# A change to a kernel

A Trainium2 kernel in raw Bass. Each change is traced through the code before it is run; then its result is given, and at the end why.

## The inputs

From the reference program:

~~~python
D_MODEL = 1024
BATCH = 1
SEQ = 2048
DEPTH = 1
D_MIX = D_MODEL
D_MLSTM = D_MIX // 2
N_MLSTM_HEADS = 4
MLSTM_HEAD_DIM = D_MLSTM // N_MLSTM_HEADS
D_CONV = D_MIX - D_MLSTM
CONV_WIDTH = 3
CHUNK = 64
FORGET_BIAS_LO = 3.0
FORGET_BIAS_HI = 6.0
N_GROUPS = 4
EXPERTS_PER_GROUP = 8
N_EXPERTS = N_GROUPS * EXPERTS_PER_GROUP
TOP_K = 2
D_FF_EXPERT = D_MODEL // 2
MOE_BLOCK = 128
RMS_EPS = 1e-6
F_OFF = 4 * D_MLSTM + N_MLSTM_HEADS
D_PROJ = 4 * D_MLSTM + 2 * N_MLSTM_HEADS + 3 * D_CONV
SPLIT_POINTS = (
    D_MLSTM,
    2 * D_MLSTM,
    3 * D_MLSTM,
    4 * D_MLSTM,
    4 * D_MLSTM + N_MLSTM_HEADS,
    4 * D_MLSTM + 2 * N_MLSTM_HEADS,
    4 * D_MLSTM + 2 * N_MLSTM_HEADS + D_CONV,
    4 * D_MLSTM + 2 * N_MLSTM_HEADS + 2 * D_CONV,
)
kernel_name = "hymba_mlstm_shortconv_hmoe_block"
_drawn_inputs = setup_inputs
def setup_inputs(seed: int = 0) -> dict:
    key = jax.random.key(seed)
    ks = jax.random.split(key, 16)
    nrm = jax.random.normal
    x = nrm(ks[0], (BATCH, SEQ, D_MODEL), jnp.float32)
    norm_mix = 1.0 + 0.02 * nrm(ks[1], (DEPTH, D_MODEL), jnp.float32)
    w_in = nrm(ks[2], (DEPTH, D_MODEL, D_PROJ), jnp.float32) * (D_MODEL ** -0.5)
    b_in = 0.01 * nrm(ks[3], (DEPTH, D_PROJ), jnp.float32)
    b_in = b_in.at[:, F_OFF:F_OFF + N_MLSTM_HEADS].add(
        jnp.linspace(FORGET_BIAS_LO, FORGET_BIAS_HI, N_MLSTM_HEADS, dtype=jnp.float32))
    conv_w = nrm(ks[4], (DEPTH, CONV_WIDTH, D_CONV), jnp.float32) * (CONV_WIDTH ** -0.5)
    w_out = nrm(ks[5], (DEPTH, D_MIX, D_MODEL), jnp.float32) * (D_MIX ** -0.5)
    norm_ffn = 1.0 + 0.02 * nrm(ks[6], (DEPTH, D_MODEL), jnp.float32)
    w_group = nrm(ks[7], (DEPTH, D_MODEL, N_GROUPS), jnp.float32) * (D_MODEL ** -0.5)
    b_group = 0.01 * nrm(ks[8], (DEPTH, N_GROUPS), jnp.float32)
    w_expert = nrm(ks[9], (DEPTH, D_MODEL, N_EXPERTS), jnp.float32) * (D_MODEL ** -0.5)
    b_expert = 0.01 * nrm(ks[10], (DEPTH, N_EXPERTS), jnp.float32)
    w_gate = nrm(ks[11], (DEPTH, N_EXPERTS, D_MODEL, D_FF_EXPERT), jnp.float32) * (D_MODEL ** -0.5)
    w_up = nrm(ks[12], (DEPTH, N_EXPERTS, D_MODEL, D_FF_EXPERT), jnp.float32) * (D_MODEL ** -0.5)
    w_down = nrm(ks[13], (DEPTH, N_EXPERTS, D_FF_EXPERT, D_MODEL), jnp.float32) * (D_FF_EXPERT ** -0.5)
    norm_final = 1.0 + 0.02 * nrm(ks[14], (D_MODEL,), jnp.float32)
    return {
        'x': x, 'norm_mix': norm_mix, 'w_in': w_in, 'b_in': b_in, 'conv_w': conv_w,
        'w_out': w_out, 'norm_ffn': norm_ffn, 'w_group': w_group, 'b_group': b_group,
        'w_expert': w_expert, 'b_expert': b_expert, 'w_gate': w_gate, 'w_up': w_up,
        'w_down': w_down, 'norm_final': norm_final,
    }
def setup_inputs(seed=0):
    import zlib
    import numpy as np
    out = dict(_drawn_inputs(seed))
    spreads = {}
    factors = {'b_group': 6.146, 'b_expert': 4.629, 'norm_final': 8.26, 'norm_ffn': 2.729}
    for name, (base, spread) in spreads.items():
        noise = np.random.default_rng([zlib.crc32(name.encode()), seed]).standard_normal(out[name].shape)
        drawn = base * np.exp(spread * noise) if base else spread * noise
        out[name] = jnp.asarray(drawn.astype(out[name].dtype))
    for name, factor in factors.items():
        out[name] = (out[name] * factor).astype(out[name].dtype)
    return out
~~~

## The kernel

This version passes the check below. Parts that the changes do not touch are left out, as marked.

~~~python
from contextlib import ExitStack
import concourse.bass as bass
from concourse import mybir
P = 128
F32 = mybir.dt.float32
I32 = mybir.dt.int32
ALU = mybir.AluOpType
ACT = mybir.ActivationFunctionType
AX = mybir.AxisListType
H = 4
CW = 3
NG, EG = 4, 8
CAP = 160
EPS = 1e-6
NEG = -1e30
def build(nc, x, xT_d, w_slots, channel_d, bias_d, w_out, w_router, late_d, w_gu, w_dn, out):
    _, S, D = x.shape
    NE, FF = w_gu.shape[0], w_dn.shape[1] * 256
    DM = D // 2
    DH = DM // H
    KT = D // P
    NTILE = S // P
    CT = 4
    TB = CT * P
    NB = S // TB
    MT = DM // P
    FT = FF // P
    GATES = 4 * DM
    CONV = GATES + 2 * H
    WC = 256
    WG = WC + 2 * H
    SLOTS_B = 14
    E1 = DH + 1
    OVMAX = (2 * S) // CAP
    NW = NE + OVMAX
    NSLOT = (NW + 1) * CAP
    R1 = CAP - P
    TQ = P // R1
    TC = D // TQ
    NR = NG + NE
    QS = float(DH) ** -0.5
# ... lines 42 to 44 left out
    hn2_d = nc.dram_tensor("hn2_rows", (S, D), F32, kind="Internal").ap()
    x2_d = nc.dram_tensor("x2_rows", (S, D), F32, kind="Internal").ap()
    slot_d = nc.dram_tensor("slot_token", (NSLOT, 1), I32, kind="Internal").ap()
    y_d = nc.dram_tensor("y_rows", (NSLOT, D), F32, kind="Internal").ap()
    with ExitStack() as ctx:
        sems = {}
        def S_(name):
            if name not in sems:
                sems[name] = ctx.enter_context(nc.semaphore(name))
            return sems[name]
        def sb(name, shape, dt=F32):
            return ctx.enter_context(nc.sbuf_tensor(name, shape, dt))
        PROJ = ctx.enter_context(nc.psum_tensor("ps_proj", [P, 2, 512], F32))
        SC = ctx.enter_context(nc.psum_tensor("ps_scores", [P, 512], F32))
        RB = ctx.enter_context(nc.psum_tensor("ps_rows", [P, 512], F32))
        NUM = ctx.enter_context(nc.psum_tensor("ps_num", [P, 2, 512], F32))
        STA = ctx.enter_context(nc.psum_tensor("ps_state", [P, 2, 512], F32))
        NBANK = [SC, RB]
        NCOL = KT + 5 * MT + CW * MT
# ... lines 64 to 71 left out
        gffn, gfin, brt = late[:, 0:D], late[:, D:2 * D], late[:, 2 * D:2 * D + NR]
        wrt = sb("wrt", [P, KT, NR])
        wo = sb("wo", [P, KT, D])
        ident = sb("ident", [P, P])
# ... lines 76 to 110 left out
        hn2 = [sb(f"hn2_{i}", [P, D]) for i in range(2)]
        rows = [buf[0:H, j * TB:(j + 1) * TB] for buf in (*x2, *hn2) for j in range(2)]
        hn2T = sb("hn2T", [P, KT, P])
        lg = sb("lg", [P, NTILE, NR])
        NWS = KT // 2
# ... lines 116 to 163 left out
        NU = len(uses)
        NUD = sum(u[1] == "D" for u in uses)
        NUA = NU - NUD
        number = {(u[0], u[2]): n for n, u in enumerate(uses)}
        def emptied(n):
            e = uses[n][1]
            before = sum(u[1] == e for u in uses[:n + 1])
            return (S_("bank_emptied_dve"), before, NUD) if e == "D" else (S_("bank_emptied_act"), before, NUA)
# ... lines 172 to 174 left out
        NCONST = 2
        OG = 5
        assert w_slots.shape[0] == SLOTS_B
        def slot_weights(n, k, c, w):
            per = WG if n == OG else WC
            return ww[n % 2][:, k * per + c:k * per + c + w]
        def own_instruction(eng):
            eng.sem_inc(S_("waits_done"), 1)
        def x2f(g):
            return hn2[g % 2][:]
        block = ctx.enter_context(nc.Block())
        @block.sync
        def _(sp):
            def load_x(b, t):
                row = (b * CT + t) * P
                if not isinstance(b, int):
                    row = nc.s_assert_within(row, TB, S - P)
                sp.dma_start(xin[t][:], xd[bass.ds(row, P)]).then_inc(S_(f"x_loaded{t}"), 16)
            def load_xT(b, half):
                col = b * TB
                if not isinstance(b, int):
                    col = nc.s_assert_within(col, TB, S - TB)
                src = xT_d[4 * half * P:4 * (half + 1) * P, bass.ds(col, TB)]
                sp.dma_start(hnT[:, 4 * half:4 * half + 4, :], src.rearrange("(k p) t -> p k t", p=P)
                             ).then_inc(S_(f"xT_loaded{half}"), 16)
            def load_xres(b, t):
                sp.dma_start(xres[t % 2][:], xd[bass.ds((b * CT + t) * P, P)]).then_inc(
                    S_(f"xres_loaded{t % 2}"), 16)
            def load_w(n):
                w = KT * (WG if n == OG else WC)
                sp.dma_start(ww[n % 2][:, 0:w], w_slots[n, :, 0:w]).then_inc(S_(f"w_loaded{n % 2}"), 16)
# ... lines 206 to 211 left out
            sp.dma_start(bias[:], bias_d.partition_broadcast(P)).then_inc(S_("biases_loaded"), 16)
            sp.dma_start(wo[:], w_out.rearrange("p (k n) -> p k n", k=KT)).then_inc(S_("wo_loaded"), 16)
            with sp.Fori(0, NB) as b:
                for n in range(2, SLOTS_B):
# ... lines 216 to 238 left out
            def expert_weights(e, first, k):
                for j in range(NWS):
                    if not first:
                        sp.wait_ge(S_("wgu_used"), (k - 1) * NWS + j + 1)
                    sp.dma_start(wgu[j], w_gu[bass.ds(e, 1), j].rearrange("o p n -> p (o n)")).then_inc(
                        S_(f"wgu_loaded{j}"), 16)
                for j in range(2):
                    if not first:
                        sp.wait_ge(S_("wd_used"), (k - 1) * 2 + j + 1)
                    sp.dma_start(wdh[j], w_dn[bass.ds(e, 1), j].rearrange("o p n -> p (o n)")).then_inc(
                        S_(f"wd_loaded{j}"), 16)
            sp.wait_ge(S_("logits_emptied"), NTILE)
            expert_weights(0, True, 0)
            sp.wait_ge(S_("routed"), 1)
# ... lines 253 to 257 left out
            for g in range(NTILE):
                if g < 2:
                    sp.wait_ge(S_(f"x2_stored{0}"), 16 * NTILE // 2)
                    sp.wait_ge(S_(f"x2_stored{1}"), 16 * NTILE // 2)
                if g >= 2:
                    sp.wait_ge(S_("moe_added"), g - 1)
# ... lines 264 to 272 left out
            for i in range(2):
                sp.wait_ge(S_(f"out_stored{i}"), 16 * NTILE // 2)
        @block.tensor
        def _(pe):
            def bank_free(b, n):
                if n == 0:
                    s, k, per = emptied(NU - 1)
                    pe.wait_ge(s, b * per)
                    pe.wait_ge(S_("bank_emptied_act"), b * NUA)
                elif n == 1:
                    pe.wait_ge(S_("bank_emptied_dve"), b * NUD)
                else:
                    s, k, per = emptied(n - 2)
                    pe.wait_ge(s, b * per + k)
            def w_here(b, n):
                pe.wait_ge(S_(f"w_loaded{n % 2}"), (b * (SLOTS_B // 2) + n // 2 + 1) * 16)
            def channels_out(b, kind, m, slot, first):
                n = number[(kind, m)]
                if first:
                    w_here(b, slot)
                bank_free(b, n)
                c = (m % 2) * P
                for k in range(KT):
                    if n == 0:
                        pe.wait_ge(S_("hnT_ready"), b * KT + k + 1)
                    mm = pe.matmul(PROJ[:, n % 2, :], slot_weights(slot, k, c, P), hnT[:, k, :],
                                   start=(k == 0), stop=(k == KT - 1))
                mm.then_inc(S_("proj_done"), 1)
            def tokens_out(b, kind, s, t, slot, first):
                n = number[(kind, (s, t))]
                if first:
                    w_here(b, slot)
                bank_free(b, n)
                w = WG if slot == OG else WC
                for k in range(KT):
                    mm = pe.matmul(PROJ[:, n % 2, 0:w], hnT[:, k, t * P:(t + 1) * P], slot_weights(slot, k, 0, w),
                                   start=(k == 0), stop=(k == KT - 1))
                mm.then_inc(S_("proj_done"), 1)
            def norm_rows(b):
                pe.wait_ge(S_("rdiag_ready"), b + 1)
                pe.matmul(RB[:], ones[:], zz[:], start=True, stop=True
                          ).then_inc(S_("norm_rows_done"), 1)
            pe.wait_ge(S_("masks_ready"), 1)
            norm_rows(0)
            with pe.Fori(0, NB) as b:
                for kind, base in (("q", 0), ("k", 2)):
                    for m in range(H):
                        channels_out(b, kind, m, base + m // 2, m % 2 == 0)
                for s in range(2):
                    for t in range(CT):
                        tokens_out(b, "o", s, t, 4 + s, t == 0)
                for t in range(CT):
                    tokens_out(b, "v", 0, t, 6, t == 0)
                pe.wait_ge(S_("gates_ready"), (b + 1) * CT)
                for j, bank in enumerate((SC, RB)):
                    for t in range(CT):
                        mm = pe.transpose(bank[0:H, t * P:(t + 1) * P], gt[:, t, j * H:(j + 1) * H], ident[:])
                    mm.then_inc(S_("gateT_done"), 1)
                for t in range(CT):
                    tokens_out(b, "v", 1, t, 7, t == 0)
                pe.wait_ge(S_("logits_emptied"), b * CT)
                pe.wait_ge(S_("rows_a_ready"), b + 1)
                pe.wait_ge(S_("rows_exp_ready"), 2 * (b + 1))
                pe.wait_ge(S_("diag_ready"), b + 1)
                own_instruction(pe)
                for j, r in enumerate((2, 5, 6)):
                    for c in range(CT):
                        o = (j * CT + c) * H
                        pe.transpose(STA[:, 0, o:o + H], rows[r][:, c * P:(c + 1) * P], ident[0:H, 0:H])
                o = 3 * CT * H
                pe.matmul(STA[:, 0, o:o + 2 * CT * H], ones[0:H, :], dg[:].rearrange("h a c g -> h (a c g)"),
                          start=True, stop=True).then_inc(S_("cols_done"), 1)
                conv = [(k, 2 * s + i, 8 + 3 * s + j, i == 0) for s in range(2)
                        for j, k in enumerate(("cc", "cx", "cb")) for i in range(2)]
                def conv_products(i):
                    kind, m, slot, first = conv[i]
                    channels_out(b, kind, m, slot, first)
                for c in range(CT):
                    q = b * CT + c
# ... lines 352 to 372 left out
                    if c == 0:
                        pe.wait_ge(S_("hn2T_ready"), b * 2 * CT)
                    else:
                        pe.wait_ge(S_("yn_ready"), q)
                    for h in range(H):
                        o = NUM[:, h // 2, (h % 2) * E1:(h % 2 + 1) * E1]
                        pe.matmul(o, arg[:, h, :], vx[:, c, h, :], start=True, stop=False)
                        mm = pe.matmul(o, qw[:, h, :], cst[:, h, :], start=False, stop=True)
                    mm.then_inc(S_("num_done"), 1)
                    pe.wait_ge(S_("kw_ready"), q + 1)
                    for h in range(H):
                        o = STA[:, h // 2, (h % 2) * E1:(h % 2 + 1) * E1]
                        mm = pe.matmul(o, kw[:, h, :], vx[:, c, h, :], start=True, stop=True)
                    mm.then_inc(S_("update_done"), 1)
                    conv_products(3 * c + 1)
                    pe.wait_ge(S_("yn_ready"), q + 1)
                    for h in range(H):
                        mm = pe.transpose(RB[:, h * P:(h + 1) * P], yn[:, h * P:(h + 1) * P], ident[:])
                    mm.then_inc(S_("ynT_done"), 1)
                    conv_products(3 * c + 2)
                def router_turn(t):
                    g = b * CT + t
                    pe.wait_ge(S_("hn2_ready"), g + 1)
                    for half in range(2):
                        if t > 0:
                            pe.wait_ge(S_("hn2T_ready"), 2 * (g - 1) + half + 1)
                        for i in range(4):
                            k = 4 * half + i
                            mm = pe.transpose(NUM[:, half, i * P:(i + 1) * P], hn2[t % 2][:, k * P:(k + 1) * P],
                                              ident[:])
                        mm.then_inc(S_("hn2T_done"), 1)
                def router_logits(t):
                    g = b * CT + t
                    pe.wait_ge(S_("hn2T_ready"), 2 * g + 2)
                    if t > 0:
                        pe.wait_ge(S_("logits_emptied"), g)
                    for k in range(KT):
                        mm = pe.matmul(STA[:, 0, 0:NR], hn2T[:, k, :], wrt[:, k, :], start=(k == 0),
                                       stop=(k == KT - 1))
                    mm.then_inc(S_("logits_done"), 1)
                pe.wait_ge(S_("wo_loaded"), 16)
                pe.wait_ge(S_("consts_loaded"), 16 * NCONST)
                s, k_, per = emptied(number[("cb", MT - 1)])
                pe.wait_ge(s, b * per + k_)
                pe.wait_ge(S_("state_ready"), (b + 1) * CT + 1)
                pe.wait_ge(S_("yT_ready"), (b + 1) * CT)
                for t in range(CT):
                    for half in range(2):
                        n = number[("w", (t, half))]
                        bank_free(b, n)
                        for k in range(KT):
                            mm = pe.matmul(PROJ[:, n % 2, :], yT[:, k, t * P:(t + 1) * P],
                                           wo[:, k, half * 512:(half + 1) * 512], start=(k == 0), stop=(k == KT - 1))
                        mm.then_inc(S_("proj_done"), 1)
                        if t > 0:
                            if half == 0:
                                router_turn(t - 1)
                            else:
                                router_logits(t - 1)
                    if t == 1:
                        with pe.If(b < NB - 1):
                            norm_rows(b + 1)
                router_turn(CT - 1)
                router_logits(CT - 1)
            mask = routing1[:, 0:NTILE * NE]
            pe.wait_ge(S_("mask_ready"), 1)
            pe.matmul(SC[:], upper[:], mask, start=True, stop=True)
            pe.matmul(RB[:], ones[:], mask, start=True, stop=True).then_inc(S_("ranks_done"), 1)
            GU = [PROJ[:, 0, :], PROJ[:, 1, :], SC[:], RB[:]]
            YM = [STA[:, 1, :], NUM[:, 0, :]]
            YT = NUM[:, 1, 0:TC]
            def x_transposes(k):
                pe.wait_ge(S_("x_gathered"), (k + 1) * 16)
                for half in range(2):
                    for i in range(4):
                        kt = 4 * half + i
                        mm = pe.transpose(NUM[:, half, i * P:(i + 1) * P], xg[:, kt * P:(kt + 1) * P], ident[:])
                    mm.then_inc(S_("xT_done"), 1)
                pe.wait_ge(S_("x4_gathered"), (k + 1) * 16)
                for c in range(TC // P):
                    mm = pe.transpose(STA[:, 0, c * P:(c + 1) * P], xg4[:, c * P:(c + 1) * P], ident[:])
                mm.then_inc(S_("xT_done"), 1)
            pe.wait_ge(S_("routed"), 1)
            n = pe.value_load(n_items[0:1, 0:1], min_val=NE, max_val=NW)
            x_transposes(0)
            with pe.Fori(0, NW) as k:
                with pe.If(k < n):
                    pe.wait_ge(S_("xT_ready"), (k + 1) * 3)
                    pe.wait_ge(S_("hid_ready"), k * 2)
                    for kt in range(KT):
                        if kt % 2 == 0:
                            pe.wait_ge(S_(f"wgu_loaded{kt // 2}"), (k + 1) * 16)
# ... lines 465 to 474 left out
                    for half in range(2):
                        if half == 1:
                            pe.wait_ge(S_("xT_ready"), (k + 2) * 3)
                        for f in range(FT):
                            if half == 0 and f % 2 == 0:
                                pe.wait_ge(S_(f"wd_loaded{f // 2}"), (k + 1) * 16)
                            mm = pe.matmul(YM[half], hT[:, f, 0:P], wd[f][:, half * 512:(half + 1) * 512],
# ... lines 482 to 489 left out
        @block.scalar
        def _(act):
            def norm_squares(b):
                for t in range(CT):
                    act.wait_ge(S_(f"x_loaded{t}"), 16 * (b + 1))
                    act.activation(xin[t][:], xin[t][:], ACT.Square, accum_out=ssx[:, 0, t:t + 1]
                                   ).then_inc(S_("ss_ready"), 1)
            act.dma_start(by_channel[:], channel_d).then_inc(S_("by_channel_loaded"), 16)
            norm_squares(0)
            act.dma_start(late[:], late_d.partition_broadcast(P)).then_inc(S_("consts_loaded"), 16)
            act.dma_start(wrt[:], w_router.rearrange("p (k n) -> p k n", k=KT)).then_inc(S_("consts_loaded"), 16)
            act.wait_ge(S_("by_channel_loaded"), 16)
            with act.Fori(0, NB) as b:
                for m in range(H):
                    n = number[("k", m)]
                    act.wait_ge(S_("proj_done"), b * NU + n + 1)
                    act.activation(kT[:, m, :], PROJ[:, n % 2, :], ACT.Identity,
                                   bias=bcol[:, 1, m:m + 1]).then_inc(S_("bank_emptied_act"), 1)
                def exp_o(s):
                    for t in range(CT):
                        sm, k_, per = emptied(number[("o", (s, t))])
                        act.wait_ge(sm, b * per + k_)
                        act.activation(og[:, t, s * WC:(s + 1) * WC], og[:, t, s * WC:(s + 1) * WC], ACT.Exp,
                                       scale=-1.0).then_inc(S_("exp_o_ready"), 1)
                exp_o(0)
                act.wait_ge(S_("gateT_done"), 2 * b + 2)
# ... lines 516 to 531 left out
                WCOL, ACOL, MCOL = CT * H, 0, 4 * CT * H
                def conv_act(i):
                    if i in (0, 1, 6, 7):
                        m = i if i < 2 else i - 4
                        n = number[("cc", m)]
                        act.wait_ge(S_("proj_done"), b * NU + n + 1)
                        if m >= 2:
                            sm, k_, per = emptied(number[("cx", m - 2)])
                            act.wait_ge(sm, b * per + k_)
                        else:
                            act.wait_ge(S_("bank_emptied_dve"), b * NUD)
                        act.activation(cc[:, m % 2, :], PROJ[:, n % 2, :], ACT.Identity,
                                       bias=bcol[:, 3, m:m + 1]).then_inc(S_("bank_emptied_act"), 1)
                for c in range(CT):
                    q = b * CT + c
                    act.wait_ge(S_("kT_done"), q + 1)
                    for h in range(H):
                        i_ = act.activation(kw[:, h, :], STA[:, 1, h * P:(h + 1) * P], ACT.Copy,
                                            scale=cols[:, WCOL + c * H + h:WCOL + c * H + h + 1])
                    i_.then_inc(S_("kw_ready"), 1)
# ... lines 552 to 554 left out
                        i_ = act.activation(wint[:, h, :], RB[:, h * P:(h + 1) * P], ACT.Exp, bias=cols[:, o:o + 1])
                    i_.then_inc(S_("wint_ready"), 1)
                    for h in range(H):
                        o = ACOL + c * H + h
                        i_ = act.activation(arg[:, h, :], arg[:, h, :], ACT.Exp, bias=cols[:, o:o + 1])
                    i_.then_inc(S_("decays_ready"), 1)
                    conv_act(3 * c)
                    conv_act(3 * c + 1)
                    act.wait_ge(S_("ynT_done"), q + 1)
                    act.activation(yT[:, 0:H, c * P:(c + 1) * P], RB[:].rearrange("p (h t) -> p h t", h=H),
                                   ACT.Copy).then_inc(S_("yT_ready"), 1)
                    conv_act(3 * c + 2)
                def router_act(t):
                    g = b * CT + t
                    for half in range(2):
                        act.wait_ge(S_("hn2T_done"), 2 * g + half + 1)
                        act.activation(hn2T[:, 4 * half:4 * half + 4, :],
                                       NUM[:, half, :].rearrange("p (k t) -> p k t", k=4),
                                       ACT.Copy).then_inc(S_("hn2T_ready"), 1)
                with act.If(b < NB - 1):
                    norm_squares(b + 1)
                for t in range(CT):
                    g = b * CT + t
                    n = number[("w", (t, 1))]
                    s, k_, per = emptied(n)
                    if t > 0:
                        router_act(t - 1)
                    act.wait_ge(s, b * per + k_)
                    if t >= 2:
                        act.wait_ge(S_(f"hn2_stored{t % 2}"), 16 * (2 * b + t // 2))
                        act.wait_ge(S_("hn2T_done"), 2 * (g - 1))
                    else:
                        act.wait_ge(S_(f"hn2_stored{t % 2}"), 32 * b)
                        act.wait_ge(S_("hn2T_done"), 2 * CT * b)
                    act.activation(hn2[t % 2][:], x2[t % 2][:], ACT.Square,
                                   accum_out=st1[:, t % 2, 3:4]).then_inc(S_("ss2_ready"), 1)
                    act.wait_ge(S_("hn2_ready"), g + 1)
                    act.dma_start(hn2_d[bass.ds(g * P, P)], hn2[t % 2][:]).then_inc(S_(f"hn2_stored{t % 2}"), 16)
                    act.dma_start(x2_d[bass.ds(g * P, P)], x2[t % 2][:]).then_inc(S_(f"x2_stored{t % 2}"), 16)
                router_act(CT - 1)
            ex = routing[:, 0:(NG + 1) * NTILE].rearrange("p (t n) -> p t n", n=NG + 1)
            act.wait_ge(S_("route_exp_in"), 1)
            act.activation(ex, ex, ACT.Exp).then_inc(S_("route_exp"), 1)
            act.wait_ge(S_("routed"), 1)
            n = act.value_load(n_items[0:1, 0:1], min_val=NE, max_val=NW)
            def x_turned(k):
                for half in range(2):
                    act.wait_ge(S_("xT_done"), k * 3 + half + 1)
                    act.activation(xT[:, 4 * half:4 * half + 4, 0:P], NUM[:, half, :].rearrange("p (k t) -> p k t", k=4),
                                   ACT.Copy).then_inc(S_("xT_ready"), 1)
                act.wait_ge(S_("xT_done"), k * 3 + 3)
                act.activation(xT[:, :, P:CAP].rearrange("p (j c) i -> p j c i", j=TQ),
                               STA[:, 0, 0:TC].rearrange("p (c j i) -> p j c i", j=TQ, i=R1),
                               ACT.Copy).then_inc(S_("xT_ready"), 1)
            x_turned(0)
            with act.Fori(0, NW) as k:
                with act.If(k < n):
                    for half in range(2):
                        act.wait_ge(S_("wgu_used"), (k + 1) * NWS)
# ... lines 614 to 619 left out
                    act.wait_ge(S_("y_stored"), 16 * k)
                    act.activation(yr[:, 0:512], STA[:, 1, :], ACT.Copy).then_inc(S_("y_emptied"), 1)
            for g in range(NTILE):
                act.wait_ge(S_("moe_added"), g + 1)
                if g >= 2:
# ... lines 625 to 628 left out
        def _(pool):
            m = S_("mask_step")
            pool.memset(ident[:], 0.0).then_inc(m, 1)
            pool.memset(cneg[:], 0.0).then_inc(m, 1)
            pool.memset(upper[:], 1.0).then_inc(m, 1)
# ... lines 634 to 654 left out
            for tile, step, base in ((order, -1, EG), (eidx, 1, 0), (ksteps, CAP, CAP), (item_n, 1, 0)):
                pool.iota(tile[:], pattern=[[step, tile.shape[1]]], base=base, channel_multiplier=0,
                          allow_small_or_imprecise_dtypes=True).then_inc(rc, 1)
            pool.iota(tok[:], pattern=[[P, NTILE]], base=0, channel_multiplier=1).then_inc(rc, 1)
            for j in range(TQ):
                pool.wait_ge(rc, 5 + j)
# ... lines 661 to 665 left out
            def rsqrt(wait_sem, value, slot, col, name, count):
                pool.wait_ge(S_(wait_sem), value)
                own_instruction(pool)
                pool.tensor_scalar(st1[:, slot, 1:2], st1[:, slot, col:col + 1], 1.0 / D, EPS, ALU.mult,
                                   ALU.add).then_inc(S_("ms_ready"), 1)
                pool.wait_ge(S_("ms_ready"), count)
                pool.tensor_tensor(st1[:, slot, 2:3], st1[:, slot, 1:2], mhalf[:], ALU.pow
                                   ).then_inc(S_(name), 1)
            def norm_scales(b):
                pool.wait_ge(S_("ss_ready"), (b + 1) * CT)
                own_instruction(pool)
                pool.tensor_scalar(ssx[:, 1, :], ssx[:, 0, :], 1.0 / D, EPS, ALU.mult, ALU.add
                                   ).then_inc(S_("ms_ready"), 1)
                pool.wait_ge(S_("ms_ready"), b + 1)
                pool.tensor_tensor(ssx[:, 2, :], ssx[:, 1, :], mhalf[:].broadcast_to([P, CT]), ALU.pow
                                   ).then_inc(S_("rs_ready"), 1)
            norm_scales(0)
            spare_rows = (OVMAX + 1) * CAP // NTILE
            SPP = spare_rows // 4
            assert spare_rows * NTILE == (OVMAX + 1) * CAP and SPP * 4 == spare_rows
            def clear_spare(g):
                rows_ = y_d[bass.ds(NE * CAP + g * spare_rows, spare_rows)].rearrange("(p r) d -> p (r d)", p=SPP)
                pool.dma_start(rows_.rearrange("p (a c) -> p a c", c=P),
                               zero_f[0:SPP].unsqueeze(1).broadcast_to([SPP, 4 * D // P, P])
                               ).then_inc(S_("spare_cleared"), 16)
            pool.dma_start(slot_d.rearrange("(p n) o -> p (n o)", n=NSLOT // 80), zero_i[:]).then_inc(
                S_("slots_cleared"), 16)
            with pool.Fori(0, NB) as b:
                with pool.If(b < NB - 1):
                    norm_scales(b + 1)
                for t in range(CT):
# ... lines 697 to 702 left out
                    if t >= 2:
                        pool.wait_ge(S_("hn2_ready"), g - 1)
                    else:
                        pool.wait_ge(S_("hn2_ready"), b * CT)
                    pool.tensor_tensor(st2[:, t % 2, 1:2], st2[:, t % 2, 0:1], mhalf[:], ALU.pow
                                       ).then_inc(S_("rs2_ready"), 1)
                    clear_spare(g)
            pool.wait_ge(S_("slots_cleared"), 16)
            pool.wait_ge(S_("spare_cleared"), 16 * NTILE)
            pool.wait_ge(S_("slots_ready"), 1)
            for t in range(NTILE):
                for j in range(2):
                    pool.indirect_dma_start(
                        slot_d, bass.IndirectOffsetOnAxis(ap=slot_i[:, j, t:t + 1], axis=0), tok[:, t:t + 1], None
                    ).then_inc(S_("slots_written"), 16)
            pool.wait_ge(S_("slots_written"), 16 * 2 * NTILE)
            for i in range(2):
                pool.wait_ge(S_(f"hn2_stored{i}"), 16 * NTILE // 2)
            def gather(k):
                pool.dma_start(idx[:, 0:1], slot_d[bass.ds(k * CAP, P)]).then_inc(S_("idx_loaded"), 16)
                tail = slot_d[bass.ds(k * CAP + P, R1)].rearrange("s o -> (s o)")
                for j in range(TQ):
# ... lines 725 to 744 left out
            def store(k):
                pool.wait_ge(S_("y_emptied"), 3 * (k + 1))
                pool.dma_start(y_d[bass.ds(k * CAP, P)], yr[:]).then_inc(S_("y_stored"), 16)
                for j in range(TQ):
                    pool.dma_start(y_d[bass.ds(k * CAP + P, R1), j * TC:(j + 1) * TC], yr4[j * R1:(j + 1) * R1]
                                   ).then_inc(S_("y4_stored"), 16)
# ... lines 751 to 758 left out
            pool.wait_ge(S_("y4_stored"), 16 * TQ * n)
            own_instruction(pool)
            for g in range(NTILE):
                if g >= 2:
                    pool.wait_ge(S_("moe_added"), g - 1)
                for j in range(2):
                    pool.indirect_dma_start(yg[j][g % 2], None, y_d,
                                            bass.IndirectOffsetOnAxis(ap=slot_i[:, j, g:g + 1], axis=0)
                                            ).then_inc(S_(f"yg_loaded{g % 2}"), 16)
                if g >= 1:
                    rsqrt("ss3_ready", g, (g - 1) % 2, 0, "rs3_ready", NB + g)
            rsqrt("ss3_ready", NTILE, (NTILE - 1) % 2, 0, "rs3_ready", NB + NTILE)
        @block.vector
        def _(dve):
            def norm_diagonals(b):
                dve.wait_ge(S_("rs_ready"), b + 1)
                for t in range(CT):
                    i_ = dve.tensor_scalar(rdiag[:, t, :], ident[:], ssx[:, 2, t:t + 1], None, ALU.mult)
                i_.then_inc(S_("rdiag_ready"), 1)
            def norm_scaled(b, half):
                dve.wait_ge(S_("norm_rows_done"), b + 1)
                dve.wait_ge(S_(f"xT_loaded{half}"), 16 * (b + 1))
                for k in range(4 * half, 4 * half + 4):
                    dve.scalar_tensor_tensor(out=hnT[:, k, :], in0=hnT[:, k, :], scalar=gmix[:, k:k + 1], in1=RB[:],
                                             op0=ALU.mult, op1=ALU.mult).then_inc(S_("hnT_ready"), 1)
            dve.wait_ge(S_("masks_ready"), 1)
            norm_diagonals(0)
            dve.wait_ge(S_("by_channel_loaded"), 16)
            for half in range(2):
                norm_scaled(0, half)
            dve.sem_inc(S_("state_ready"), 1)
            with dve.Fori(0, NB) as b:
                def done(n):
                    dve.wait_ge(S_("proj_done"), b * NU + n + 1)
                    return PROJ[:, n % 2, :]
                E = S_("bank_emptied_dve")
                for h in range(H):
                    ps = done(number[("q", h)])
                    dve.tensor_scalar(qT[:, h, :], ps, bcol[:, 0, h:h + 1], QS, ALU.add, ALU.mult).then_inc(E, 1)
                def v_evac(s):
                    for t in range(CT):
                        ps = done(number[("v", (s, t))])
                        dve.tensor_tensor(vx[:, t, 2 * s:2 * s + 2, 0:DH],
                                          ps[:, 0:WC].rearrange("p (h d) -> p h d", h=2),
                                          bvo[:, 0, s * WC:(s + 1) * WC].rearrange("p (h d) -> p h d", h=2),
                                          ALU.add).then_inc(E, 1)
                dve.wait_ge(S_("biases_loaded"), 16)
                for s in range(2):
                    for t in range(CT):
                        ps = done(number[("o", (s, t))])
                        if s == 1:
                            dve.tensor_tensor(gt[:, t, :], ps[:, WC:WG], bgt, ALU.add
# ... lines 811 to 850 left out
                dve.wait_ge(S_("cols_done"), b + 1)
                dve.tensor_copy(cols[:], STA[:, 0, 0:5 * CT * H]).then_inc(S_("cols_ready"), 1)
                dve.wait_ge(S_("cols_ready"), b + 1)
                dve.tensor_copy(uu[:, :, 0:2], uu[:, :, TB:TB + 2]).then_inc(S_("halo_ready"), 1)
                dve.wait_ge(S_("halo_ready"), b + 1)
                EM, DC = 2 * CT * H, 3 * CT * H
                def conv_dve(i):
                    s, i = i // 6, i % 6
                    if i < 2:
                        return
                    m = 2 * s + i % 2
                    if i < 4:
                        ps = done(number[("cx", m)])
                        sm, k_, per = emptied(number[("cc", m)])
                        dve.wait_ge(sm, b * per + k_)
                        dve.scalar_tensor_tensor(out=uu[:, m, 2:TB + 2], in0=ps, scalar=bcol[:, 4, m:m + 1],
                                                 in1=cc[:, m % 2, :], op0=ALU.add, op1=ALU.mult).then_inc(E, 1)
                        return
                    z = S_("conv_step")
                    v = 3 * (b * MT + m)
                    if m % 2 == 0:
                        sm, k_, per = emptied(number[("cx", m + 1)])
                    else:
                        sm, k_, per = emptied(number[("cb", m - 1)])
                    dve.wait_ge(sm, b * per + k_)
                    dve.tensor_scalar(zz[:], uu[:, m, 0:TB], cwc[:, 0, m:m + 1], None, ALU.mult).then_inc(z, 1)
                    for j in (1, 2):
                        dve.wait_ge(z, v + j)
                        dve.scalar_tensor_tensor(out=zz[:], in0=uu[:, m, j:TB + j], scalar=cwc[:, j, m:m + 1],
                                                 in1=zz[:], op0=ALU.mult, op1=ALU.add).then_inc(z, 1)
                    dve.wait_ge(z, v + 3)
                    ps = done(number[("cb", m)])
                    dve.scalar_tensor_tensor(out=yT[:, MT + m, :], in0=ps, scalar=bcol[:, 2, m:m + 1], in1=zz[:],
                                             op0=ALU.add, op1=ALU.mult).then_inc(E, 1)
                for c in range(CT):
# ... lines 886 to 901 left out
                    dve.wait_ge(S_("num_done"), q + 1)
                    nv = NUM[:, :, 0:2 * E1].rearrange("p a (h e) -> p a h e", h=2)
                    d = S_("den_step")
                    dv = nv[:, :, :, DH:E1].rearrange("p a h o -> p a (h o)")
# ... lines 906 to 920 left out
                                                      in1=og[:, c, h * P:(h + 1) * P], op0=ALU.mult, op1=ALU.mult)
                    i_.then_inc(S_("yn_ready"), 1)
                    dve.wait_ge(S_("update_done"), q + 1)
                    dve.wait_ge(S_("state_ready"), q + 1)
                    for h in range(H):
                        o = DC + c * H + h
                        i_ = dve.scalar_tensor_tensor(out=cst[:, h, :], in0=cst[:, h, :], scalar=cols[:, o:o + 1],
                                                      in1=STA[:, h // 2, (h % 2) * E1:(h % 2 + 1) * E1],
                                                      op0=ALU.mult, op1=ALU.add)
                    i_.then_inc(S_("state_ready"), 1)
                    conv_dve(3 * c + 1)
                    conv_dve(3 * c + 2)
                def logits(t):
                    g = b * CT + t
                    dve.wait_ge(S_("logits_done"), g + 1)
                    dve.tensor_tensor(lg[:, bass.ds(g, 1), :].rearrange("p o n -> p (o n)"), STA[:, 0, 0:NR], brt,
                                      ALU.add).then_inc(S_("logits_emptied"), 1)
                dve.wait_ge(S_("consts_loaded"), 16 * NCONST)
                for t in range(CT):
                    g = b * CT + t
                    dve.wait_ge(S_(f"xres_loaded{t % 2}"), 16 * (2 * b + t // 2 + 1))
                    if t >= 2:
                        dve.wait_ge(S_(f"x2_stored{t % 2}"), 16 * (2 * b + t // 2))
                    else:
                        dve.wait_ge(S_(f"x2_stored{t % 2}"), 32 * b)
                    for half in range(2):
                        ps = done(number[("w", (t, half))])
                        dve.tensor_tensor(x2[t % 2][:, half * 512:(half + 1) * 512], ps,
                                          xres[t % 2][:, half * 512:(half + 1) * 512], ALU.add).then_inc(E, 1)
                    if t < 3:
                        with dve.If(b < NB - 1):
                            if t == 0:
                                norm_diagonals(b + 1)
                            else:
                                norm_scaled(b + 1, t - 1)
                    dve.wait_ge(S_("rs2_ready"), g + 1)
                    dve.scalar_tensor_tensor(out=hn2[t % 2][:], in0=x2[t % 2][:], scalar=st2[:, t % 2, 1:2],
                                             in1=gffn, op0=ALU.mult, op1=ALU.mult).then_inc(S_("hn2_ready"), 1)
                    if t > 0:
                        logits(t - 1)
                logits(CT - 1)
            rt = S_("route_step")
            count = [0]
            def then(ins):
                count[0] += 1
                ins.then_inc(rt, 1)
                dve.wait_ge(rt, count[0])
            def area(base, at, *shape):
                n = 1
                for s in shape:
                    n *= s
                v = base[:, at:at + n]
                if len(shape) == 2:
                    v = v.rearrange("p (a b) -> p a b", b=shape[1])
                if len(shape) == 3:
                    v = v.rearrange("p (a b c) -> p a b c", b=shape[1], c=shape[2])
                return v
            T = NTILE
# ... lines 979 to 1000 left out
            pos = area(routing1, 1536, T, NE)
            dve.wait_ge(S_("logits_emptied"), NTILE)
            dve.wait_ge(S_("route_consts"), 7 + TQ)
            gl, el = lg[:, :, 0:NG], lg[:, :, NG:NR]
# ... lines 1005 to 1008 left out
            def first_of_max(oh, pk, val, mx, od_):
                w = list(oh.shape)
                then(dve.tensor_tensor(pk, val, mx.broadcast_to(w), ALU.is_ge))
                then(dve.tensor_tensor(pk, pk, od_, ALU.mult))
                then(dve.tensor_reduce(pmax, pk, AX.X, ALU.max))
                then(dve.tensor_tensor(oh, pk, pmax.broadcast_to(w), ALU.is_equal))
# ... lines 1015 to 1076 left out
            with dve.Fori(0, NW) as k:
                with dve.If(k < n):
# ... lines 1079 to 1085 left out
                    dve.wait_ge(S_("y_stored"), 16 * k)
                    dve.tensor_copy(yr[:, 512:1024], NUM[:, 0, :]).then_inc(S_("y_emptied"), 1)
                    dve.wait_ge(S_("wd_used"), 2 * k + 2)
                    dve.wait_ge(S_("y4_stored"), 16 * TQ * k)
                    dve.tensor_copy(yr4, NUM[:, 1, 0:TC]).then_inc(S_("y_emptied"), 1)
            def finish(g):
                dve.wait_ge(S_("rs3_ready"), g + 1)
                dve.scalar_tensor_tensor(out=xres[g % 2][:], in0=x2f(g), scalar=st1[:, g % 2, 2:3], in1=gfin,
                                         op0=ALU.mult, op1=ALU.mult).then_inc(S_("out_ready"), 1)
# ... lines 1095 to 1105 left out
def _packed(i):
    import numpy as np
    P = 128
    def by_partition(w):
        k = w.shape[0] // P
        return w.reshape(k, P, -1).transpose(1, 0, 2).reshape(P, -1)
# ... lines 1112 to 1127 left out
    both = np.stack([gate.reshape(ne, d // 256, 2, P, ff), up.reshape(ne, d // 256, 2, P, ff)], axis=4)
# ... lines 1129 to 1138 left out
def kernel(**inputs):
# ... lines 1140 to 1144 left out
    for name, a in _packed({k: np.asarray(v) for k, v in inputs.items()}).items():
        a = np.ascontiguousarray(a)
        arrays[f"in_{name}"] = a
        args.append(nc.dram_tensor(f"in_{name}", a.shape, mybir.dt.from_np(a.dtype), kind="ExternalInput").ap())
    out = nc.dram_tensor("out_rows", inputs["x"].shape, F32, kind="ExternalOutput").ap()
# ... lines 1150 to 1153 left out
~~~

## The check

Each version is built for the chip and then run in the instruction-level simulator with its race detector on. The run must end, and the outputs must be finite and agree with the reference within bounds. A version can fail by a data race, a semaphore race, a deadlock, NaN or inf, wrong values, a read of memory that it has not written, or a refusal by the build. The simulator fills memory that was never written with NaN and refuses most reads of bytes that still belong to an earlier tile.

## Change 1, to the kernel above

~~~diff
--- before.py
+++ after.py
@@ -314,10 +314,28 @@
                           ).then_inc(S_("norm_rows_done"), 1)
             pe.wait_ge(S_("masks_ready"), 1)
             norm_rows(0)
+            def router_turn(g, t):
+                pe.wait_ge(S_("hn2_ready"), g + 1)
+                for half in range(2):
+                    for i in range(4):
+                        k = 4 * half + i
+                        mm = pe.transpose(NUM[:, half, i * P:(i + 1) * P], hn2[t % 2][:, k * P:(k + 1) * P], ident[:])
+                    mm.then_inc(S_("hn2T_done"), 1)
+            def router_logits(g, t):
+                pe.wait_ge(S_("hn2T_ready"), 2 * g + 2)
+                if 0 < t < CT - 1 or isinstance(g, int):
+                    pe.wait_ge(S_("logits_emptied"), g)
+                for k in range(KT):
+                    mm = pe.matmul(STA[:, 0, 0:NR], hn2T[:, k, :], wrt[:, k, :], start=(k == 0),
+                                   stop=(k == KT - 1))
+                mm.then_inc(S_("logits_done"), 1)
             with pe.Fori(0, NB) as b:
                 for kind, base in (("q", 0), ("k", 2)):
                     for m in range(H):
                         channels_out(b, kind, m, base + m // 2, m % 2 == 0)
+                        if kind == "q" and m in (1, 2):
+                            with pe.If(b > 0):
+                                (router_turn if m == 1 else router_logits)(b * CT - 1, CT - 1)
                 for s in range(2):
                     for t in range(CT):
                         tokens_out(b, "o", s, t, 4 + s, t == 0)
@@ -390,26 +408,6 @@
                         mm = pe.transpose(RB[:, h * P:(h + 1) * P], yn[:, h * P:(h + 1) * P], ident[:])
                     mm.then_inc(S_("ynT_done"), 1)
                     conv_products(3 * c + 2)
-                def router_turn(t):
-                    g = b * CT + t
-                    pe.wait_ge(S_("hn2_ready"), g + 1)
-                    for half in range(2):
-                        if t > 0:
-                            pe.wait_ge(S_("hn2T_ready"), 2 * (g - 1) + half + 1)
-                        for i in range(4):
-                            k = 4 * half + i
-                            mm = pe.transpose(NUM[:, half, i * P:(i + 1) * P], hn2[t % 2][:, k * P:(k + 1) * P],
-                                              ident[:])
-                        mm.then_inc(S_("hn2T_done"), 1)
-                def router_logits(t):
-                    g = b * CT + t
-                    pe.wait_ge(S_("hn2T_ready"), 2 * g + 2)
-                    if t > 0:
-                        pe.wait_ge(S_("logits_emptied"), g)
-                    for k in range(KT):
-                        mm = pe.matmul(STA[:, 0, 0:NR], hn2T[:, k, :], wrt[:, k, :], start=(k == 0),
-                                       stop=(k == KT - 1))
-                    mm.then_inc(S_("logits_done"), 1)
                 pe.wait_ge(S_("wo_loaded"), 16)
                 pe.wait_ge(S_("consts_loaded"), 16 * NCONST)
                 s, k_, per = emptied(number[("cb", MT - 1)])
@@ -426,14 +424,14 @@
                         mm.then_inc(S_("proj_done"), 1)
                         if t > 0:
                             if half == 0:
-                                router_turn(t - 1)
+                                router_turn(b * CT + t - 1, t - 1)
                             else:
-                                router_logits(t - 1)
+                                router_logits(b * CT + t - 1, t - 1)
                     if t == 1:
                         with pe.If(b < NB - 1):
                             norm_rows(b + 1)
-                router_turn(CT - 1)
-                router_logits(CT - 1)
+            router_turn(NTILE - 1, CT - 1)
+            router_logits(NTILE - 1, CT - 1)
             mask = routing1[:, 0:NTILE * NE]
             pe.wait_ge(S_("mask_ready"), 1)
             pe.matmul(SC[:], upper[:], mask, start=True, stop=True)
@@ -499,7 +497,15 @@
             act.dma_start(late[:], late_d.partition_broadcast(P)).then_inc(S_("consts_loaded"), 16)
             act.dma_start(wrt[:], w_router.rearrange("p (k n) -> p k n", k=KT)).then_inc(S_("consts_loaded"), 16)
             act.wait_ge(S_("by_channel_loaded"), 16)
+            def router_act(g):
+                act.wait_ge(S_("hn2T_done"), 2 * g + 2)
+                for half in range(2):
+                    act.activation(hn2T[:, 4 * half:4 * half + 4, :],
+                                   NUM[:, half, :].rearrange("p (k t) -> p k t", k=4),
+                                   ACT.Copy).then_inc(S_("hn2T_ready"), 1)
             with act.Fori(0, NB) as b:
+                with act.If(b > 0):
+                    router_act(b * CT - 1)
                 for m in range(H):
                     n = number[("k", m)]
                     act.wait_ge(S_("proj_done"), b * NU + n + 1)
@@ -564,13 +570,6 @@
                     act.activation(yT[:, 0:H, c * P:(c + 1) * P], RB[:].rearrange("p (h t) -> p h t", h=H),
                                    ACT.Copy).then_inc(S_("yT_ready"), 1)
                     conv_act(3 * c + 2)
-                def router_act(t):
-                    g = b * CT + t
-                    for half in range(2):
-                        act.wait_ge(S_("hn2T_done"), 2 * g + half + 1)
-                        act.activation(hn2T[:, 4 * half:4 * half + 4, :],
-                                       NUM[:, half, :].rearrange("p (k t) -> p k t", k=4),
-                                       ACT.Copy).then_inc(S_("hn2T_ready"), 1)
                 with act.If(b < NB - 1):
                     norm_squares(b + 1)
                 for t in range(CT):
@@ -578,7 +577,7 @@
                     n = number[("w", (t, 1))]
                     s, k_, per = emptied(n)
                     if t > 0:
-                        router_act(t - 1)
+                        router_act(g - 1)
                     act.wait_ge(s, b * per + k_)
                     if t >= 2:
                         act.wait_ge(S_(f"hn2_stored{t % 2}"), 16 * (2 * b + t // 2))
@@ -591,7 +590,7 @@
                     act.wait_ge(S_("hn2_ready"), g + 1)
                     act.dma_start(hn2_d[bass.ds(g * P, P)], hn2[t % 2][:]).then_inc(S_(f"hn2_stored{t % 2}"), 16)
                     act.dma_start(x2_d[bass.ds(g * P, P)], x2[t % 2][:]).then_inc(S_(f"x2_stored{t % 2}"), 16)
-                router_act(CT - 1)
+            router_act(NTILE - 1)
             ex = routing[:, 0:(NG + 1) * NTILE].rearrange("p (t n) -> p t n", n=NG + 1)
             act.wait_ge(S_("route_exp_in"), 1)
             act.activation(ex, ex, ACT.Exp).then_inc(S_("route_exp"), 1)
@@ -787,6 +786,12 @@
             for half in range(2):
                 norm_scaled(0, half)
             dve.sem_inc(S_("state_ready"), 1)
+            def logits(g):
+                dve.wait_ge(S_("logits_done"), g + 1)
+                own_instruction(dve)
+                at = bass.ds(g if isinstance(g, int) else nc.s_assert_within(g, 0, NTILE - 1), 1)
+                dve.tensor_tensor(lg[:, at, :].rearrange("p o n -> p (o n)"), STA[:, 0, 0:NR], brt,
+                                  ALU.add).then_inc(S_("logits_emptied"), 1)
             with dve.Fori(0, NB) as b:
                 def done(n):
                     dve.wait_ge(S_("proj_done"), b * NU + n + 1)
@@ -795,6 +800,9 @@
                 for h in range(H):
                     ps = done(number[("q", h)])
                     dve.tensor_scalar(qT[:, h, :], ps, bcol[:, 0, h:h + 1], QS, ALU.add, ALU.mult).then_inc(E, 1)
+                    if h == 2:
+                        with dve.If(b > 0):
+                            logits(b * CT - 1)
                 def v_evac(s):
                     for t in range(CT):
                         ps = done(number[("v", (s, t))])
@@ -930,11 +938,6 @@
                     i_.then_inc(S_("state_ready"), 1)
                     conv_dve(3 * c + 1)
                     conv_dve(3 * c + 2)
-                def logits(t):
-                    g = b * CT + t
-                    dve.wait_ge(S_("logits_done"), g + 1)
-                    dve.tensor_tensor(lg[:, bass.ds(g, 1), :].rearrange("p o n -> p (o n)"), STA[:, 0, 0:NR], brt,
-                                      ALU.add).then_inc(S_("logits_emptied"), 1)
                 dve.wait_ge(S_("consts_loaded"), 16 * NCONST)
                 for t in range(CT):
                     g = b * CT + t
@@ -957,8 +960,8 @@
                     dve.scalar_tensor_tensor(out=hn2[t % 2][:], in0=x2[t % 2][:], scalar=st2[:, t % 2, 1:2],
                                              in1=gffn, op0=ALU.mult, op1=ALU.mult).then_inc(S_("hn2_ready"), 1)
                     if t > 0:
-                        logits(t - 1)
-                logits(CT - 1)
+                        logits(g - 1)
+            logits(NTILE - 1)
             rt = S_("route_step")
             count = [0]
             def then(ins):
~~~

### Trace

1. Hunks in order.
- PE: `router_turn(g, t)` and `router_logits(g, t)` move above the loop. The turn loses its per-half `hn2T_ready` wait. `logits_emptied` is waited on only if `0 < t < CT - 1 or isinstance(g, int)`. Touched: NUM banks 0 and 1, STA bank 0, hn2, hn2T.
- PE: under `b > 0`, turn `b*CT-1` follows q1 and its logits follow q2.
- PE: old definitions are removed; calls take g; the final pair runs after the loop with g=15.
- ACT: `router_act(g)` waits once for `2*g+2`. It runs at the loop top under `b > 0`, and once after the loop.
- DVE: `logits(g)` gains `own_instruction` and `s_assert_within`. It runs after the q2 evacuation under `b > 0`, and once after the loop.

2. Counts. With S=2048, NTILE=16, CT=4, NB=4. In block 0 turns 0, 1 and 2 run. Block 1 runs turn 3, then 4, 5, 6; block 3 runs 11, then 12, 13, 14; turn 15 follows the loop. Each g occurs once and in rising order on PE, ACT and DVE. `hn2T_done` and `hn2T_ready` end at 32, `logits_done` and `logits_emptied` at 16.

3. Is NUM overwritten while ACT still reads it, now that `pe.wait_ge(S_("hn2T_ready"), 2 * (g - 1) + half + 1)` is gone? Before turn g, PE has passed `router_logits(g-1)`, whose `pe.wait_ge(S_("hn2T_ready"), 2 * g + 2)` evaluates to 2g for g-1. For turn 3 that is 6, both halves of turn 2. For turn 4, logits 3 waited for 8. Both halves were read, so the removed wait was implied. At t=0, NUM also had DVE readers of the numerators; `yn_ready` at q+1 is waited on in chunk 3 before PE reaches the output phase.

4. Can hn2T be overwritten while PE reads it? ACT for g waits `hn2T_done` at 2g+2. PE increments that after the transposes of turn g, which follow the matmuls of logits g-1. The Trainium skill on TensorE says matmuls start and complete in program order, so those reads have finished. The wait now covers both halves before the first copy, which is stricter than before.

5. STA bank 0 at t=3 in the loop: the `logits_emptied` wait is skipped. Does DVE's read of logits 2 race with PE's logits 3 write?
- `hn2_ready` at 4 does not cover it, because DVE issues `logits(g - 1)` after that increment.
- Between lie q0, q1 and q2. q2 has n=2 if q uses are numbered first, which `if n == 0: pe.wait_ge(S_("hnT_ready")...` in the shared channel code supports; the list itself is partly left out.
- `bank_free(b, 2)` waits on `emptied(0)`, in block 1 `bank_emptied_dve >= NUD + 1`. That increment belongs to DVE's q0 evacuation in block 1, after the block-0 logits 2 read on the strict-FIFO VectorE queue, with the increment fired on completion.
PE passes this in `channels_out("q", 2)` before it calls `router_logits`. The bank is empty by then. After the loop g is the int 15, and the explicit wait for 15 is kept.

6. STA bank 0 at t=0 has no `logits_emptied` wait, as before. Its previous reader is the DVE state update; `state_ready >= (b+1)*CT+1` covers it. Logits 3 itself was read before `pe.wait_ge(S_("logits_emptied"), b * CT)` let the column products overwrite the bank; for b=1 that needs 4, and DVE's deferred logits 3 supplies the fourth.

7. NUM in block 1, chunk 0: PE waits for `hn2T_ready >= b*2*CT` = 8. ACT's deferred act on g=3 raises it from 6 to 8. Between the turn and this point, printed PE work writes only PROJ, SC, RB and STA.

8. hn2[1] now stays live into the next block. Who overwrites it?
- `rows` 6 and 7 lie in hn2[1], rows 4 and 5 in hn2[0]. Their writers are in lines left out. ACT, however, has passed `router_act(b*CT-1)` at the top of the block, so it waited for `hn2T_done` 8 before any row write.
- DVE has passed `logits_done >= 4` after q2, which follows turn 3 on PE. Any DVE row write after the q phase is ordered.
- The Square at t=1 writes hn2[1] after `hn2T_done >= 2*CT*b`, 8 in block 1, exactly the deferred turn's total. At t=3 it waits for `2*(g-1)`: with g=7, 12, turn 5, the last reader of hn2[1].
No printed writer gets ahead of the turn.

9. Deadlock in block 1? ACT at the top waits for `hn2T_done` 8. PE needs q0, q1 and `hn2_ready` 4.
- q0 needs the last w evacuation, `bank_emptied_act >= NUA` and `hnT_ready` 9 to 16. DVE supplied the latter at t=1 and t=2 of block 0. All are prior-block work.
- q1 needs `bank_emptied_dve >= NUD`, also prior work.
- `hn2_ready` 4 needs ACT's Square at t=3, issued before the back edge, then Pool's rs2, then DVE.
- DVE before its block-0 end waits for logits 2, which PE issues after w(3,1) and ACT's `router_act(2)`. ACT runs that before the t=3 Square.
- q2 needs DVE's q0 evacuation, which does not need ACT. PE logits 3 needs ACT's two copies. DVE waits for it only after evacuating q2. q3 needs q1 emptied.
ACT then reaches k0, whose product follows on PE. No cycle appears.

10. End of loop. PE waits for `hn2_ready` 16, does turn 15, ACT copies to 32, PE logits waits for 32 and 15, DVE logits gives 16. SP's `wait_ge(S_("logits_emptied"), NTILE)` and DVE's own wait then pass. ACT reaches `router_act(15)` after the t=3 stores are issued, without dependence on routing.

11. Range of the register index. At b=0, `b*CT-1` would be -1. The body is inside `If(b > 0)`, so executed values are 3, 7, 11. `s_assert_within(g, 0, NTILE - 1)` narrows the range for `bass.ds`, the form `load_x` already uses. Waits use g+1 and 2g+2, never below 0, and the bare g wait is skipped for the deferred call. Whether the builder minds the intermediate -1 is not shown.

12. Operands and data: the transposes, matmuls, copies and add keep their engines and memories. `wrt` and `brt` were guarded by `consts_loaded` in block 0 before any deferred use. `own_instruction(dve)` adds to `waits_done`, which no printed line waits on, so no wait can be met wrongly.

13. Do the neighbours on PROJ suffer? The added PE work touches no PROJ bank and does not increment `proj_done`; `logits` does not increment `bank_emptied_dve`. NU, NUD and NUA remain valid.

14. Weighing: no fault was found. The riskiest new access is the deferred logits write to STA bank 0 without a `logits_emptied` wait, closed by q2's `pe.wait_ge(s, b * per + k)`. The remaining doubt is in the unprinted row writers and the register range at b=0. The forecast is that the version passes.

Verdict before the run: it passes the check (chance of passing: 89 in 100).

### Result

The version passed the check. It also gave the right result on a Trainium2 chip.

## Why change 1 passed

A near version failed with a data race:

~~~text
PsumBankConflict: PSUM bank conflict (core 0): PE WRITE(ps_state) and the earlier DVE READ(ps_state) both use PSUM bank 6, partitions 0-31, and nothing orders them: the earlier instruction is DVE instruction #595 and engine PE is only synchronized with DVE instructions through #594.
Prior Instruction I-3035 : DVE TensorTensor out=[dt.float32@lg_set:R[DVE_tmp_3040][[576, 128], [1, 36]]] in=[dt.float32@ps_state_set:[[1024, 128], [1, 36]], dt.float32@late_set+2048:[[2084, 128], [1, 36]]] op=AluOpType.add  update:S[logits_emptied]++1
[cut]
~~~

From that version to this one:

~~~diff
--- before.py
+++ after.py
@@ -324,5 +324,5 @@
             def router_logits(g, t):
                 pe.wait_ge(S_("hn2T_ready"), 2 * g + 2)
-                if 0 < t < CT - 1:
+                if 0 < t < CT - 1 or isinstance(g, int):
                     pe.wait_ge(S_("logits_emptied"), g)
                 for k in range(KT):
~~~

The weak place is STA bank 0. DVE's `logits` reads it and the next `router_logits` on PE overwrites it. The code's rule is that an engine may reuse the bank only after a wait whose increment follows the other engine's read.

For the deferred calls (g = 3, 7, 11), no `logits_emptied` wait is issued. Between the two accesses PE passes `bank_free(b, 2)`, which needs `b * NUD + 1` from DVE's q0 evacuation. DVE issues that after `logits(g - 1)` of the previous block, and the skill's VectorE queue is strict FIFO.

After the loop no projection comes between. `router_turn(NTILE - 1, CT - 1)` waits for `hn2_ready` 16, and DVE increments that before `logits(g - 1)` with g = 15. Only `or isinstance(g, int)` makes PE wait for `logits_emptied` 15.

The near version had `if 0 < t < CT - 1:`, false for t = 3. Its message names a PE write against DVE's add, #595, in bank 6. That is STA bank 0, after two PROJ banks, SC, RB and two NUM banks. PE knew DVE only through #594. The register-indexed `lg` output marks an in-loop read; likely it is g = 14 against PE's g = 15, since the message does not give g. The fixed version's chip result was right; no chip result is shown for the near version.

The trace in hindsight. The forecast was right. Step 5 decided it: it separated the deferred calls, closed by q2's wait for `NUD + 1`, from the call after the loop, closed by the explicit wait for 15. The near version's message confirms that the second wait is needed. 

Step 5 rested on q uses being numbered first in a partly left-out list. Step 8 rested on unprinted writers of `rows`. Step 11 left the intermediate -1 at b = 0 open; the pass shows that the build accepts it, and that the unprinted row writers raised no race in the simulator.

To carry over. When the last trip's work is deferred into the next loop trip and also peeled after the loop, check each PSUM reuse separately on both paths: a wait implied by the next trip's projections does not exist after the loop.
